# A change to a kernel

A Trainium2 kernel in raw Bass. Each change is traced through the code before it is run; then its result is given, and at the end why.

## The inputs

From the reference program:

~~~python
D_MODEL = 1024
BATCH = 1
SEQ = 512
DEPTH = 1
DEC_BATCH = 8
DEC_SEQ = 4
PAST_LEN = 4096
PAGE_SIZE = 128
S5_WIDTH = D_MODEL // 2
S5_GROUP = 16
S5_GROUPS = S5_WIDTH // S5_GROUP
S5_STATE = 64
CONV_WIDTH = D_MODEL // 2
CONV_K = 31
N_MEM = 256
XA_HEADS = 4
XA_HEAD_DIM = D_MODEL // 8
XA_WIDTH = XA_HEADS * XA_HEAD_DIM
N_BRANCH = 3
IN_WIDTH = S5_WIDTH + 2 * CONV_WIDTH + XA_WIDTH + N_BRANCH * D_MODEL
PEER_HEADS = 8
PEER_NKEYS = 128
PEER_N_EXPERTS = PEER_NKEYS * PEER_NKEYS
PEER_KEY_DIM = D_MODEL // 4
PEER_HALF = PEER_KEY_DIM // 2
PEER_TOPK = 16
PEER_BLOCK = 256
RMS_EPS = 1e-6
LN_EPS = 1e-5
kernel_name = 'hybrid_s5_conformer_memxattn_peer_step'
~~~

The reference program's inputs, by name, type and shape:

~~~text
x_prompt: float32 [1, 512, 1024]
x_sample: float32 [8, 4, 1024]
mem_prompt: float32 [1, 256, 1024]
state_ssm_re: float32 [1, 8, 32, 64]
state_ssm_im: float32 [1, 8, 32, 64]
state_conv: float32 [1, 8, 30, 512]
cache_mem_k: float32 [1, 8, 256, 4, 128]
cache_mem_v: float32 [1, 8, 256, 4, 128]
norm1_g: float32 [1, 1024]
w_in: float32 [1, 1024, 5120]
b_in: float32 [1, 5120]
s5_log_dt: float32 [1, 32]
s5_a_re: float32 [1, 32, 64]
s5_a_im: float32 [1, 32, 64]
s5_b_re: float32 [1, 32, 64, 16]
s5_b_im: float32 [1, 32, 64, 16]
s5_c_re: float32 [1, 32, 16, 64]
s5_c_im: float32 [1, 32, 16, 64]
s5_d: float32 [1, 32, 16]
s5_glu_w: float32 [1, 512, 512]
s5_glu_b: float32 [1, 512]
w_s5_proj: float32 [1, 512, 1024]
conv_dw_w: float32 [1, 31, 512]
conv_dw_b: float32 [1, 512]
conv_ln_g: float32 [1, 512]
conv_ln_b: float32 [1, 512]
w_conv_proj: float32 [1, 512, 1024]
mem_norm_g: float32 [1, 1024]
w_mem_k: float32 [1, 1024, 512]
w_mem_v: float32 [1, 1024, 512]
w_xa_proj: float32 [1, 512, 1024]
w_out: float32 [1, 1024, 1024]
norm2_g: float32 [1, 1024]
peer_w_q: float32 [1, 1024, 2048]
peer_sub_keys: float32 [1, 2, 128, 128]
peer_u: float32 [1, 16384, 1024]
peer_v: float32 [1, 16384, 1024]
final_norm_g: float32 [1024]
~~~

## The kernel

This version passes the check below. Parts that the changes do not touch are left out, as marked.

~~~python
from contextlib import ExitStack
import concourse.bass as bass
from concourse import mybir
F32 = mybir.dt.float32
I32 = mybir.dt.int32
U32 = mybir.dt.uint32
ALU = mybir.AluOpType
ACT = mybir.ActivationFunctionType
AX = mybir.AxisListType
P = 128
D = 1024
KD = D // P
HALF = 512 // P
# ... lines 14 to 28 left out
MEM = 256
# ... lines 30 to 104 left out
EXPERTS = ([(t, h) for t in range(3) for h in range(PH)] + [(4, 0), (4, 1)] + [(3, h) for h in range(PH)])
NJ = len(EXPERTS)
BLOCKS = [range(lo, hi) for lo, hi in ((0, 4), (4, 8), (8, 12), (12, 16), (16, 20), (20, 24), (24, 26), (26, 30),
                                       (30, NJ - 1), (NJ - 1, NJ))]
BLOCK_OF = {n: b for b, jobs in enumerate(BLOCKS) for n in jobs}
SPLIT = 10
def whole(n, j):
    return EXPERTS[n][0] == TILES or (n == NJ - 1 and j >= SPLIT)
def block_of(n, j):
    return BLOCK_OF[n] - int(n == NJ - 1 and j < SPLIT)
def vector_rows(n):
    return (15,) if n == NJ - 1 else ()
def groups_of(n):
    ends = (4, 8, 12, 16) if n < NJ - 1 else (4, 8, 10, 11, 12, 13, 14, 15, 16)
    return [range(lo, hi) for lo, hi in zip((0,) + ends, ends)]
GROUPS = [(n, r) for n in range(NJ) for r in groups_of(n)]
# ... lines 121 to 123 left out
for _n in range(NJ):
# ... lines 125 to 144 left out
def hybrid_step(nc, a, o):
    ctx = ExitStack()
    with ctx:
        def sem(name):
            return ctx.enter_context(nc.semaphore(name))
        R = 10496
# ... lines 151 to 191 left out
        memT = at(R + 24576, KD, MEM)
# ... lines 193 to 220 left out
        B8 = at(SM + 84, 2, G)
        A4 = at(SM + 148, G)
        B4 = at(SM + 180, G)
        dve_t = at(SM + 212, 2, 64)
        A64 = at(SM + 472, 2, G)
        B64 = at(SM + 536, 2, G)
        rcol = at(SM + 600, 2)
        mcol = at(SM + 634, 2)
        mx_b, nmx_b, asum_b, ars_b = (at(SM + 602 + 8 * i, 4, 2) for i in range(4))
        kT_b = at(22912, HEADS, MEM)
        vm_b = at(23936, 896), at(38144, P)
        def values_b(m, h):
            n = 512 * m + P * h
            return vm_b[0][:, n:n + P] if n < 896 else vm_b[1]
        def shares_b(b):
            return (qT, cact)[b][:, 0:2, 0:FIRST]
        h2sq = at(30976, KD, FIRST)
        xbT = at(44728, KD, FIRST)
        late_w = at(0, 4, 1024)
        kept_w = at(33024, 4, 1024)
        qbuf = at(4096, 2, 2, RQ)
        gsg_b = at(22912, 2, 3, REST)
        merged_b = at(44728, KD, REST)
        h2T_b = at(47032, KD, REST)
        h2sq_b = at(38328, KD, RQ)
        rcol_b = at(SM + 634, 3)
        xbT_b = at(6144, KD, RQ)
        ytile = at(6144, D)
        gf = at(23808, D)
        rings = at(12544, 4, 2 * D), at(24832, RING - 4, 2 * D)
        diag = at(37120, DIAGS, P)
        def row(g):
            i = g % RING
            return rings[0][:, i, :] if i < 4 else rings[1][:, i - 4, :]
        def xb(t):
            return at(10496 + 1024 * t if t < 2 else 38328 + 1024 * (t - 2), D)
        def h2(t):
            return at(42680 + 1024 * t if t < 2 else 20736 + 1024 * (t - 2), D)
        def sc(n):
            if n < 24:
                start = (6144 + 544 * n if n < 4 else 20736 + 544 * (n - 4) if n < 8 else 6144 + 544 * (n - 4) if n < 10
                         else 41592 + 544 * (n - 10) if n < 12 else 5632 + 256 * (n - 12) if n < 14
                         else 6144 + 544 * (n - 8) if n < 16 else 47032 + 256 * (n - 16))
            else:
                start = 9664 + 544 * (n - 24) if n < 26 else 44728 + 256 * (n - 26)
            return at(start, 2, P)
        S0 = 49440
        idx = at(S0, 8, TOPK).bitcast(U32)
        weight = at(S0 + 128, 8, TOPK)
        dots = at(S0 + 256, 2, TOPK)
        gel = at(S0 + 288, 2, TOPK)
        cv = at(S0 + 320, 4, TOPK)
        ce = at(S0 + 384, 4, TOPK)
        gate = ce
        esum = at(S0 + 448, 4)
        ers = at(S0 + 452, 4)
        tv = at(S0 + 456, 2, TOPK)
        tif = at(S0 + 488, 2, TOPK)
        tiu = at(S0 + 520, 2, TOPK).bitcast(U32)
        ciu = at(S0 + 552, TOPK).bitcast(U32)
        hlu = at(S0 + 568, 2, TOPK).bitcast(U32)
        hlf = at(S0 + 600, 2, TOPK)
        i12 = at(S0 + 632, 2, TOPK)
        top = at(S0 + 664, 1)
        cand = at(S0 + 672, 16, 16)
        eq = at(S0 + 928, 16, 16)
        Q0 = 50720
        fold = at(Q0 + 192, 32)
        fold64 = at(SM + 640, 64)
        fss, frs = at(Q0 + 226, 1), at(Q0 + 227, 1)
        fss_b = at(Q0 + 224, 1)
        iota16 = at(Q0 + 228, TOPK)
        def c(name, i=0, n=1):
            s = COLS[name][0] + i
            return const[:, s:s + n]
        consts_in, s5_in, x_in, mem_in, h0_in = (sem(n) for n in ("consts_in", "s5_in", "x_in", "mem_in", "h0_in"))
        w_in = [sem(f"w_in{i}") for i in range(WS)]
        full = [sem(f"full{i}") for i in range(4)]
        free = [sem(f"free{i}") for i in range(4)]
        made = sem("made")
        pool_step, dve_step, conv_step, scan_step, route_step = (sem(n) for n in (
            "pool_step", "dve_step", "conv_step", "scan_step", "route_step"))
        msq_ok, xsq_ok, rms_ok, m_ok, n_ok = (sem(n) for n in ("msq_ok", "xsq_ok", "rms_ok", "m_ok", "n_ok"))
        sums_ok, key_step = sem("squares_added"), sem("memory_keys_scaled")
        epad_ok, s5_scan_in = sem("epad_ok"), sem("s5_functions_ok")
        ain_zero, ain_ok, conv_out, mem_out, state_out = (sem(n) for n in (
            "ain_history_in", "ain_ok", "conv_out", "mem_out", "state_out"))
        t_zero, t_in = sem("t_zero"), sem("t_in")
        us_zero, ubuf_ok, u_ok, scan_ok, ybuf_ok, y_in = (sem(n) for n in (
            "us_zero", "ubuf_ok", "u_in_chunks", "scan_ok", "ybuf_ok", "y_in"))
        max_ok, p_ok, exp_ok = (sem(n) for n in ("max_ok", "p_ok", "samples_exp_ok"))
        swapped_in, q_zero, q_masked, p_zero, p_masked, first_q_out = (sem(n) for n in (
            "swapped_states_in", "q_zero", "q_masked", "p_zero", "p_masked", "first_query_out"))
        p_half = sem("first_half_masked")
        chunks_ok = sem("chunks_added")
        half_routed = sem("half_routed")
        kv_copied, bmax_ok, bp_ok = sem("memory_copied"), sem("late_max_ok"), sem("late_shares_ok")
        cin = [sem(f"cache_in{i}") for i in range(3)]
        c_used = [sem(f"cache_used{i}") for i in range(3)]
        zz_ok, zg_ok, lnx_ok, lsq_ok, lr_ok, cact_ok = (sem(n) for n in (
            "zz_ok", "zg_ok", "lnx_ok", "lsq_ok", "lr_ok", "cact_ok"))
        merged_ok, x2_in, h2T_ok, h2sq_ok, square_sums, rcol_ok, xbT_ok, first_q, gf_in, iota_ok = (sem(n) for n in (
            "merged_ok", "x2_in", "h2T_ok", "h2sq_ok", "square_sums", "rcol_ok", "xbT_ok", "first_query", "gf_in", "iota_ok"))
        h2sq_added = sem("h2sq_added")
        routed, cdiff, cexp = (sem(n) for n in ("routed", "cdiff", "cexp"))
        row_in = [sem(f"row_in{i}") for i in range(RING)]
        u_used, gel_ok, w_ok, diag_ok, gate_ok = (sem(n) for n in ("u_used", "gel_ok", "w_ok", "diag_ok", "gate_ok"))
        v_used = [sem("v_used_by_pe"), sem("v_used_by_dve")]
        slot_free = sem("slot_free")
        acc_step, acc_ok, fsq_ok, fms_ok, frt_ok, yt_ok, yt_out = (sem(n) for n in (
            "acc_step", "acc_ok", "fsq_ok", "fms_ok", "frt_ok", "yt_ok", "yt_out"))
        bank_full = [sem(f"bank_full{i}") for i in range(4)]
        bank_free = [sem(f"bank_free{i}") for i in range(4)]
        late_in = [sem(f"late_w_in{i}") for i in range(4)]
        kept_in = [sem(f"kept_w_in{i}") for i in range(4)]
        x2b_in, mergeb_ok, h2sqb_ok, h2rb_ok, rcolb_ok, xbTb_ok = (sem(n) for n in (
            "x2b_in", "mergeb_ok", "h2sqb_ok", "h2rb_ok", "rcolb_ok", "xbTb_ok"))
        block = ctx.enter_context(nc.Block())
        def pair(name):
            return pairs[JOB[name][0]]
        def filled(eng, name):
            p, n = JOB[name]
            eng.wait_ge(full[p], n + 1)
            return pairs[p]
        def emptied(eng, name):
            p, n = JOB[name]
            eng.wait_ge(free[p], n + 1)
        def drained(name):
            return free[JOB[name][0]]
        def bank(name):
            i = BANK[name][0]
            return pairs[2 + i // 2][:, i % 2, :]
        def bank_filled(eng, name):
            i, n = BANK[name]
            eng.wait_ge(bank_full[i], n + 1)
            return bank(name)
        def bank_emptied(eng, name):
            i, n = BANK[name]
            eng.wait_ge(bank_free[i], n + 1)
        def bank_drained(name):
            return bank_free[BANK[name][0]]
        def flat(p, n=TOK):
            return p.rearrange("p a b -> p (a b)")[:, 0:n]
        def two(p):
            return p[:, :, 0:HT]
        def one_bank(p):
            return p[:, 0, 0:FIRST]
        def grouped(p, lo, hi):
            return [p[:, i // 7, 72 * (i % 7):72 * (i % 7) + 72] for i in range(hi - lo)]
        def halves(v):
            return v.rearrange("p (a b) -> p a b", a=2)
        def utq(j):
            v = ut[:, j, :]
            return (v[:, 0:SEQ].rearrange("p (j c) -> p j c", j=L),
                    v[:, SEQ:].rearrange("p (t b) -> p t b", t=NT))
# ... lines 376 to 382 stand in the diff
                    before = LOADED_BEFORE[name]
                    sp.wait_ge(full[before % 4], before // 4 + 1)
                sp.dma_start(wring[:, s, 0:k * P], src).then_inc(w_in[s], 16)
            def cache(lo, hi):
                for n in range(lo, hi):
                    if n >= 3:
                        sp.wait_ge(c_used[n % 3], n // 3)
                    src = a["cache_k"][n] if n < NB else a["cache_v"][n - NB]
                    sp.dma_start(cring[:, n % 3, :], src).then_inc(cin[n % 3], 16)
            def gates(lo, hi):
                for n in range(lo, hi):
                    load(GATES[n], a["w_in"][16 + 8 * (n % 3) + n // 3])
# ... lines 395 to 400 stand in the diff
                if j == 1:
                    sp.dma_start(s5p, a["s5_pack"]).then_inc(s5_in, 16)
            sp.dma_start(h0.rearrange("p a b c -> p (a b c)"), a["h0"]).then_inc(h0_in, 16)
            for j in range(4):
                load(f"u{j}", a["w_in"][j])
            for j in range(4):
                load(f"ag{j}", a["w_in"][8 + j])
                load(f"ai{j}", a["w_in"][4 + j])
            for j in range(4):
                load(f"q{j}", a["w_in"][12 + j])
            gates(0, 2)
            filled(sp, "T")
            cache(0, 3)
            gates(2, 7)
            cache(3, 11)
            gates(7, 22)
            cache(11, 16)
            gates(22, 24)
            for j in range(4):
                load(f"glu{j}", a["glu_w"][j], HALF)
            def products(lo, hi):
                for n in PRODUCTS[lo:hi]:
                    q, b = int(n[1]), int(n[3])
                    load(n, a["proj"][b][q], HALF)
            products(0, 5)
            filled(sp, "glu3")
            products(5, 8)
            sp.dma_start(h2T, a["x_t"][:, :, 0:FIRST]).then_inc(x2_in, 16)
            products(8, 12)
            sp.dma_start(kT_b, kT).then_inc(kv_copied, 16)
            products(12, 14)
            for m, v in enumerate(vm_b):
                sp.dma_start(v, vm.rearrange("p a b -> p (a b)")[:, 896 * m:896 + P * m]).then_inc(kv_copied, 16)
            products(14, 18)
            sp.dma_start(h2T_b, a["x_t"][:, :, FIRST:]).then_inc(x2b_in, 16)
            products(18, 3 * KD)
            for j in range(8):
                load(f"o{j}", a["w_out"][j])
            def late_load(name, src, k=KD):
                m = BANK_LOADS.index(name)
                if m < 4:
                    before = JOB_NUMBER[f"o{m + 2}"]
                    sp.wait_ge(full[before % 4], before // 4 + 1)
                elif m < 6:
                    sp.wait_ge(first_q, m - 1)
                else:
                    bank_filled(sp, BANK_LOADS[m - 4])
                sp.dma_start(late_w[:, m % 4, 0:k * P], src).then_inc(late_in[m % 4], 16)
            def kept_loads():
                sp.wait_ge(lnx_ok, 2 * HALF - 1)
                for i in range(4):
                    sp.dma_start(kept_w[:, i, :], a["peer_q"][2 + i]).then_inc(kept_in[i], 16)
            for h in range(PH):
                if h == 1:
                    kept_loads()
                for b in range(2):
                    if f"Aq{h}.{b}" not in KEPT:
                        late_load(f"Aq{h}.{b}", a["peer_q"][2 * h + b])
            for q in range(KD):
                for b in range(3):
                    late_load(f"g{q}.{b}", a["w_in"][16 + 8 * b + q])
                    late_load(f"p{q}.{b}", a["proj"][b][q], HALF)
            for j in range(KD):
                late_load(f"w{j}", a["w_out"][j])
            sp.wait_ge(mergeb_ok, 2 * KD)
            sp.dma_start(gf, a["final_g"].partition_broadcast(P)).then_inc(gf_in, 16)
            for h in range(PH):
                for b in range(2):
                    late_load(f"q{h}.{b}", a["peer_q"][2 * h + b])
            for n, t in enumerate((0, 1, 2, 4, 3)):
                sp.wait_ge(yt_ok, n + 1)
                rows = P if t < TILES else NB * NT
                if t == 3:
                    break
                sp.dma_start(o["y"][t * P:t * P + rows, :], ytile[0:rows, :]).then_inc(yt_out, 16)
            for half in range(2):
                sp.wait_ge(yt_ok, TILES + 1 + half)
                cols = slice(512 * half, 512 * half + 512)
                sp.dma_start(o["y"][3 * P:4 * P, cols], ytile[:, cols]).then_inc(yt_out, 16)
            sp.wait_ge(yt_out, 16 * (TILES + 2))
            sp.wait_ge(conv_out, 16 * (1 + HALF))
            sp.wait_ge(mem_out, 32)
            sp.wait_ge(state_out, 32)
        @block.gpsimd
        def _(pool):
# ... lines 486 to 540 left out
            for g in range(TOPK * NJ):
# ... lines 542 to 561 left out
        def _(pe):
# ... lines 563 to 595 left out
            def keys_of_memory(j):
                w = loaded(f"k{j}")
                ps = begin(f"k{j}")
                for k in range(KD):
                    if j == 0:
                        pe.wait_ge(m_ok, k + 1)
                    mm = pe.matmul(ps[:, 0, 0:MEM], w[:, k, :], memT[:, k, :], start=(k == 0), stop=(k == KD - 1))
# ... lines 603 to 617 left out
            for j in range(4):
# ... lines 619 to 622 left out
                for m in range(2):
                    for k in range(KD):
                        mm = pe.matmul(ps[:, m, (j - 1) * P:(j + 1) * P], memT[:, k, m * P:(m + 1) * P],
# ... lines 626 to 944 left out
                            mm = pe.matmul(ps[:, MEM * h:MEM * (h + 1)], qT[:, 2 * b + h, t * P:(t + 1) * P],
                                           kT_b[:, 2 * b + h, :], start=True, stop=True)
                            if h == 1:
                                mm.then_inc(bank_full[BANK[name][0]], 1)
                            yield
                            continue
                        for m in range(2):
                            part = share[:, h, P * m:P * (m + 1)]
                            if stage == "t":
                                n = 2 * h + m
                                mm = pe.transpose(ps[:, P * n:P * (n + 1)], part, ident)
                            else:
                                mm = pe.matmul(ps[:, P * h:P * (h + 1)], values_b(m, 2 * b + h), part,
                                               start=(m == 0), stop=(m == 1))
                            if h == 1 and m == 1:
                                mm.then_inc(bank_full[BANK[name][0]], 1)
                            yield
            def rest_of_trunk():
                for h in range(EARLY_HEADS, PH):
                    yield from first_heads(h, h + 1)
                    if h == 3:
                        yield from late_attention(2, "a")
                    if h == 4:
                        yield from late_attention(2, "t")
                    if h == 5:
                        yield from late_attention(2, "o")
                        yield from late_attention(3, "a")
                    if h == 6:
                        yield from late_attention(3, "t")
                for q in range(KD):
                    for b in range(3):
                        yield from dense(f"g{q}.{b}", nT[:, :, FIRST:], KD)
                        if (q, b) == (0, 2):
                            yield from late_attention(3, "o")
                            for k in range(2):
                                bank_emptied(pe, f"bo3.{k}")
                        yield from dense(f"p{q}.{b}", (zg, cact, qT)[b][:, :, FIRST:], HALF)
                for _ in range(8):
                    yield
                pe.wait_ge(mergeb_ok, 2 * KD)
                for j in range(KD):
                    yield from dense(f"w{j}", merged_b, KD)
                for _ in range(4):
                    yield
                for t in range(2, 5):
                    yield from turned(f"ht{t}.0", h2T_b, t, P if t < TILES else NB * NT, 4)
                for b in range(2):
                    yield from dense_query(0, b)
                yield from late_squares()
                for t in range(2, 5):
                    yield from turned(f"ht{t}.1", h2T_b, t, P if t < TILES else NB * NT, KD)
                for _ in range(4):
                    yield
                for t in range(2, 5):
                    for b in range(2):
                        yield from turned(f"xt{t}.{b}", xbT_b, t, P, KD)
                for h in range(PH):
                    for b in range(2):
                        if h + 1 < PH:
                            yield from dense_query(h + 1, b)
                    if h + 1 == PH:
                        for _ in range(15):
                            yield
                    for b in range(2):
                        ps = begin_bank(f"s{h}.{b}")
                        bank_emptied(pe, f"q{h}.{b}")
                        for t in range(3):
                            mm = pe.matmul(ps[:, t * P:(t + 1) * P], qbuf[:, h % 2, b, t * P:(t + 1) * P],
                                           keys[:, b, :], start=True, stop=True)
                            if t == 2:
                                mm.then_inc(bank_full[BANK[f"s{h}.{b}"][0]], 1)
                            yield
            def dense_query(h, b):
                yield from dense(f"q{h}.{b}", xbT_b[:, :, 0:REST], KD, None if h else xbTb_ok)
            late = rest_of_trunk()
            for p in range(2):
                emptied(pe, f"xt{p}")
            for n in range(NJ):
                rows = P if EXPERTS[n][0] < TILES else 32
                mine = [j for j in range(TOPK) if j not in vector_rows(n)]
# ... lines 1025 to 1031 stand in the diff
                    if j in mine:
                        g = TOPK * n + j
                        nth = V_USERS[g][1]
                        begun = g == 0 or block_of((g - 1) // TOPK, (g - 1) % TOPK) != b
                        ended = g == TOPK * NJ - 2 or block_of((g + 1) // TOPK, (g + 1) % TOPK) != b
                        if begun and b >= 2:
                            pe.wait_ge(acc_step, b - 1)
                        pe.wait_ge(diag_ok, nth)
                        d, v = diag[:, (nth - 1) % DIAGS, :], row(g)[:, D:]
                        for h in range(2):
                            if whole(n, j):
                                mm = pe.matmul(acc[0:rows, h, :], d[:, 0:rows], v[:, h * 512:(h + 1) * 512],
                                               start=begun, stop=ended)
                                continue
                            for r in range(2):
                                own, put = slice(64 * r, 64 * r + 64), slice(64 * ((r + h) % 2), 64 * ((r + h) % 2) + 64)
                                mm = pe.matmul(acc[put, r, :], d[own, 0:64], v[own, h * 512:(h + 1) * 512],
                                               start=begun, stop=ended)
                        mm.then_inc(v_used[0], 1)
                    for _ in range(late_matmuls(j)):
                        next(late, None)
        @block.scalar
# ... lines 1054 to 1059 stand in the diff
                act.activation(xsq[:, k, :], nT[:, k, :], ACT.Square).then_inc(xsq_ok, 1)
            def key_out(j):
                ps = filled(act, f"k{j}")
                act.activation(kT[:, j, :], ps[:, 0, 0:MEM], ACT.Copy).then_inc(drained(f"k{j}"), 1)
            for j in range(3):
                key_out(j)
            emptied(act, "ssx")
            act.activation(xr, xr, ACT.Sqrt).then_inc(rms_ok, 1)
            emptied(act, "ssm")
            act.activation(mr, mr, ACT.Sqrt)
            act.activation(mcol, mcol, ACT.Sqrt).then_inc(rms_ok, 1)
            act.wait_ge(s5_in, 16)
            act.activation(at(tab, G), s5p[:, 0:G], ACT.Tanh, scale=1.0 / 16).then_inc(s5_scan_in, 1)
            key_out(3)
            act.wait_ge(epad_ok, 1)
            act.activation(at(tab + 288 * 2, 288), at(tab + 288 * 2, 288), ACT.Tanh, scale=0.5).then_inc(s5_scan_in, 1)
            act.activation(at(tab + 288 * 3, 288), at(tab, 288), ACT.Sin)
            act.activation(at(tab + 288 * 4, 288), at(tab + 288, 288), ACT.Sin)
            act.activation(at(tab + 2304, G), at(tab + 2304, G), ACT.Sin, scale=0.5).then_inc(s5_scan_in, 1)
            act.wait_ge(consts_in, 16)
            ps = filled(act, "v")
            act.wait_ge(key_step, 1)
            act.activation(vm[:, 0, :], ps[:, 0, :], ACT.Copy, scale=mcol[:, 0:1])
            act.activation(vm[:, 1, :], ps[:, 1, :], ACT.Copy, scale=mcol[:, 1:2]).then_inc(drained("v"), 1)
            hist = ain[:, :, ARUN:].rearrange("p c (b k) -> p c b k", b=NB)
            def glu_input(j):
                ps = filled(act, f"ag{j}")
                if j >= 2:
                    act.wait_ge(ain_ok, j - 1)
                act.activation(halves(sg[:, j % 2, :]), two(ps), ACT.Sigmoid, bias=c("b_in", 8 + j)
                               ).then_inc(drained(f"ag{j}"), 1)
                ps = filled(act, f"ai{j}")
                act.activation(ain[:, j, PAD:PAD + HT], ps[:, 0, 0:HT], ACT.Identity, bias=c("b_in", 4 + j))
                act.activation(ain[:, j, PAD + HT:ARUN], ps[:, 1, 0:SEQ - HT], ACT.Identity, bias=c("b_in", 4 + j))
                act.activation(hist[:, j, :, PAD:], ps[:, 1, SEQ - HT:HT].rearrange("p (b t) -> p b t", b=NB),
                               ACT.Identity, bias=c("b_in", 4 + j)).then_inc(drained(f"ai{j}"), 1)
            def gates(lo, hi):
                for n in range(lo, hi):
                    ps = filled(act, GATES[n])
                    act.activation(gsg[:, n, :], one_bank(ps), ACT.Sigmoid, bias=c("b_in", 16 + 8 * (n % 3) + n // 3)
                                   ).then_inc(drained(GATES[n]), 1)
            for j in range(4):
                ps = filled(act, f"u{j}")
                dst = utq(j)
                act.activation(dst[0][:, :, 0:HT // L], ps[:, 0, 0:HT].rearrange("p (c j) -> p j c", j=L),
                               ACT.Identity, bias=c("b_in", j))
                act.activation(dst[0][:, :, HT // L:NC], ps[:, 1, 0:SEQ - HT].rearrange("p (c j) -> p j c", j=L),
                               ACT.Identity, bias=c("b_in", j))
                act.activation(dst[1], ps[:, 1, SEQ - HT:HT].rearrange("p (b t) -> p t b", b=NB),
                               ACT.Identity, bias=c("b_in", j)).then_inc(drained(f"u{j}"), 1)
            glu_input(0)
            glu_input(1)
            ps = filled(act, "TT")
            act.activation(turned_T, flat(ps, 1024), ACT.Copy).then_inc(drained("TT"), 1)
            def turned_functions(b):
                ps = flat(filled(act, f"ET{b}"), 1024).rearrange("p (g n) -> p g n", g=8)
                act.activation(ET[:, 8 * b:8 * b + 8, :], ps, ACT.Copy).then_inc(drained(f"ET{b}"), 1)
            turned_functions(0)
            ps = flat(filled(act, "T"), 1024).rearrange("p (g o) -> p o g", o=32)
            last = Tm[:, L - 1]
            act.activation(last, ps[:, 0:CG, :], ACT.Copy).then_inc(drained("T"), 1)
            act.wait_ge(t_zero, 1)
            emptied(act, "T")
            for i in range(L - 1):
                act.dma_start(Tm[0:CG * (i + 1), i], last[CG * (L - 1 - i):, :]).then_inc(t_in, 16)
            for b in range(1, 4):
                if b == 2:
                    act.wait_ge(ubuf_ok, 16)
                turned_functions(b)
            glu_input(2)
            for i, (lo, hi) in enumerate(PARTS):
                ps = filled(act, f"z0{i}")
                for k in range(0, hi - lo, 7):
                    n = min(7, hi - lo - k)
                    part = ps[:, k // 7, 0:72 * n].rearrange("p (g n) -> p g n", g=n)
                    act.activation(Z[:, 0, lo + k:lo + k + n, NB + 1:], part[:, :, 0:NC], ACT.Copy)
                    ins = act.activation(zs[:, lo + k:lo + k + n, :], part[:, :, NC:], ACT.Copy)
                ins.then_inc(drained(f"z0{i}"), 1)
            for i in range(3):
                emptied(act, f"z0{i}")
# ... lines 1140 to 1395 left out
            for g in range(TOPK * NJ):
                n, j = g // TOPK, g % TOPK
                k = GROUP_OF[n, j]
                if j == GROUPS[k][1][0]:
                    gelu_of(k)
                    if g == TOPK * NJ - 1:
# ... lines 1402 to 1412 left out
                if j == (2 if n else 7) and n + 1 < NJ:
# ... lines 1414 to 1428 left out
        def _(dve):
# ... lines 1430 to 1436 left out
            for k in range(KD):
                dve.wait_ge(msq_ok, k + 1)
                ts(memT[:, k, :], memT[:, k, :], c("gm", k), None, ALU.mult).then_inc(m_ok, 1)
# ... lines 1440 to 1908 left out
            def add_block(b):
                n = BLOCKS[b][-1]
                last = TOPK * n + TOPK - 1 + (SPLIT if n == NJ - 2 else 0)
# ... lines 1912 to 1936 left out
                        link(dve.reciprocal(ars_b[:, n, :], asum_b[:, n, :]))
                        share = shares_b(b)
                        tt(share, share, ars_b[:, n, :].unsqueeze(2).to_broadcast([P, 2, MEM]), ALU.mult
                           ).then_inc(bp_ok, 1)
                for q in range(KD):
                    dst = merged_b[:, q, :]
                    for b in range(3):
                        yield PLACE[f"p{q}.{b}"] + 6
                        bank_emptied(dve, f"g{q}.{b}")
                        ps = bank_filled(dve, f"p{q}.{b}")
                        g = gsg_b[:, q % 2, b, :]
                        tt(g if b else dst, g, ps[:, 0:REST], ALU.mult).then_inc(bank_drained(f"p{q}.{b}"), 1)
                        if b:
                            bank_emptied(dve, f"p{q}.{b}")
                            dve.wait_ge(mergeb_ok, 2 * q + b - 1)
                            bank_emptied(dve, f"p{q}.0")
                            tt(dst, dst, g, ALU.add).then_inc(mergeb_ok, 1)
                for j in range(KD):
                    yield PLACE[f"w{j}"] + 8
                    if j == 0:
                        dve.wait_ge(x2b_in, 16)
                    ps = bank_filled(dve, f"w{j}")
                    tt(h2T_b[:, j, :], ps[:, 0:REST], h2T_b[:, j, :], ALU.add).then_inc(bank_drained(f"w{j}"), 1)
                    bank_emptied(dve, f"w{j}")
                    ts(xbT_b[:, j, 0:REST], h2T_b[:, j, :], c("g2", j), None, ALU.mult)
                    ts(xbT_b[:, j, REST:].rearrange("p (r t) -> p r t", r=3),
                       h2T_b[:, j, FIRST:].unsqueeze(1).to_broadcast([P, 3, 32]), c("g2", j), None, ALU.mult
                       ).then_inc(xbTb_ok, 1)
                yield PLACE["sq"] + 8
                ps = bank_filled(dve, "sq")
                ts(rcol_b, ps[:, 0:12].rearrange("p (t c) -> p t c", t=3)[:, :, 0], 1.0 / D, RMS_EPS, ALU.mult, ALU.add
                   ).then_inc(bank_drained("sq"), 1)
                yield PLACE["sq"] + 10
                dve.wait_ge(h2rb_ok, 1)
                dve.reciprocal(rcol_b, rcol_b).then_inc(rcolb_ok, 1)
            late = rest_of_trunk()
            due = next(late)
            finished = 0
            def scores_in(n):
                t, h = EXPERTS[n]
                for b in range(2):
                    if t < 2:
                        bank_emptied(dve, f"As{h}.{b}")
                    elif t < TILES:
                        bank_emptied(dve, f"s{h}.{b}")
                    else:
                        for k in range(4):
                            bank_emptied(dve, f"s{4 * h + k}.{b}")
            route_first()
            dve.wait_ge(rcol_ok, 2)
            link(dve.reciprocal(rcol, rcol))
            dve.sem_inc(rcol_ok, 1)
            for t in range(2):
                emptied(dve, f"ht{t}")
                emptied(dve, f"xt{t}")
            def first_routes():
                for n in range(1, LAG + 1):
                    yield from route(n)
            def mean_of(t):
                rows = P if t < TILES else NB * NT
                dve.wait_ge(fsq_ok, finished + 1)
                ts(frs[0:rows, :], fss[0:rows, :], 1.0 / D, RMS_EPS, ALU.mult, ALU.add).then_inc(fms_ok, 1)
            def scaled(t):
                rows = P if t < TILES else NB * NT
                dve.wait_ge(frt_ok, finished + 1)
                link(dve.reciprocal(frs[0:rows, :], frs[0:rows, :]))
                stt(ytile[0:rows, :], h2(t)[0:rows, :], frs[0:rows, 0:1], gf[0:rows, :], ALU.mult, ALU.mult
                    ).then_inc(yt_ok, 1)
            for n in range(NJ):
                ways = first_routes() if n == 0 else route(n + LAG) if n + LAG < NJ else iter(())
                for j in range(TOPK):
                    dot(n, j)
                    k = 4 * n + j // GROUP
                    if j % GROUP == 0 and k and (n < NJ - 1 or j <= 8):
                        weigh(k - 1)
                    if n == NJ - 1 and j >= 8 and j == GROUPS[GROUP_OF[n, j]][1][-1]:
                        weigh(GROUP_OF[n, j])
                    if n == 0 and j == GROUP - 1:
                        gates(0)
                    for _ in range(2 if n else 5 if j >= GROUP else 0):
# ... lines 2017 to 2023 stand in the diff
                    if n in FINISH:
                        if j == 8:
                            if not finished:
                                dve.wait_ge(gf_in, 16)
                            dve.wait_ge(acc_step, BLOCK_OF[n - 1])
                            dve.sem_inc(acc_ok, 1)
                        if j == 12:
                            mean_of(FINISH[n])
                        if j == 15:
                            scaled(FINISH[n])
                            finished += 1
                for _ in ways:
                    pass
            last = TOPK * NJ - 1
            dve.wait_ge(v_used[0], V_USERS[last - 1][1])
            dve.wait_ge(w_ok, len(GROUPS))
            for half in range(2):
                cols = slice(512 * half, 512 * half + 512)
                stt(h2(3)[:, cols], row(last)[:, D + 512 * half:D + 512 * half + 512], weight[:, (NJ - 1) % 8, 15:16],
                    pairs[BLOCK_OF[NJ - 1] % 2][:, half, :], ALU.mult, ALU.add).then_inc(acc_ok, 1)
            dve.wait_ge(fsq_ok, finished + 2)
            ts(frs, fss, fss_b, D * RMS_EPS, ALU.add, ALU.add).then_inc(fms_ok, 1)
            dve.wait_ge(frt_ok, finished + 1)
            link(dve.reciprocal(frs, frs))
            for half in range(2):
                cols = slice(512 * half, 512 * half + 512)
                stt(ytile[:, cols], h2(3)[:, cols], frs, gf[:, cols], ALU.mult, ALU.mult).then_inc(yt_ok, 1)
OUTS = (("y", (TOK, D)), ("ssm_p", (P, G)), ("ssm_s", (P, G, NB)), ("conv_p", (P, HALF, PAD)),
        ("conv_s", (P, HALF, NB, PAD)), ("mem_k", (P, HEADS, MEM)), ("mem_v", (P, 2, 512)))
def kernel(x_prompt, x_sample, mem_prompt, state_ssm_re, state_ssm_im, state_conv,
           cache_mem_k, cache_mem_v, norm1_g, w_in, b_in, s5_log_dt, s5_a_re, s5_a_im,
           s5_b_re, s5_b_im, s5_c_re, s5_c_im, s5_d, s5_glu_w, s5_glu_b, w_s5_proj,
           conv_dw_w, conv_dw_b, conv_ln_g, conv_ln_b, w_conv_proj, mem_norm_g,
           w_mem_k, w_mem_v, w_xa_proj, w_out, norm2_g, peer_w_q, peer_sub_keys,
           peer_u, peer_v, final_norm_g):
    import numpy as np
    import concourse.bacc as bacc
    from concourse.bass_utils import run_bass_kernel_spmd
    def cols(v):
        return np.asarray(v).reshape(-1, P).T
    def blocks(w):
        w = np.asarray(w)
        k, m = w.shape
        return np.ascontiguousarray(w.reshape(k // P, P, m // P, P).transpose(2, 1, 0, 3)).reshape(m // P, P, k)
    def stack(re, im):
        re, im = np.asarray(re), np.asarray(im)
        return np.concatenate([np.moveaxis(re, 1, 0), np.moveaxis(im, 1, 0)], 0)
    x = np.concatenate([np.asarray(x_prompt)[0], np.asarray(x_sample).reshape(NB * NT, D)], 0)
    conv_w = np.asarray(conv_dw_w)[0].T.reshape(HALF, P, TAPS).transpose(1, 0, 2).reshape(P, HALF * TAPS)
    keys = np.asarray(peer_sub_keys)[0].transpose(2, 0, 1).reshape(P, 2 * P)
    d_rows = np.tile(np.asarray(s5_d)[0].T, (L, 1))
    consts = np.concatenate([cols(b_in[0]), cols(norm1_g[0]), cols(mem_norm_g[0]), cols(norm2_g[0]),
                             cols(s5_glu_b[0]), conv_w, cols(conv_dw_b[0]), cols(conv_ln_g[0]),
                             cols(conv_ln_b[0]), d_rows, keys], 1)
    br, bi, cr, ci = (np.asarray(v)[0] for v in (s5_b_re, s5_b_im, s5_c_re, s5_c_im))
    cr, ci = cr.transpose(0, 2, 1), ci.transpose(0, 2, 1)
    ar, ai = np.asarray(s5_a_re)[0], np.asarray(s5_a_im)[0]
    s5 = np.concatenate([np.tile(np.asarray(s5_log_dt), (P, 1)), stack(ar, ar), stack(ai, ai)]
                        + [stack(*v).reshape(P, G * CG) for v in ((br, bi), (bi, br), (cr, ci), (ci, cr))], 1)
    hr, hi = (np.asarray(v)[0].transpose(1, 2, 0) for v in (state_ssm_re, state_ssm_im))
    given = {
        "x_t": x.T.reshape(KD, P, TOK).transpose(1, 0, 2),
        "mem_t": np.asarray(mem_prompt)[0].T.reshape(KD, P, MEM).transpose(1, 0, 2),
        "consts": consts, "s5_pack": s5,
        "h0": np.stack([stack(hr, hi), stack(hi, hr)], 1).reshape(P, 2 * G * NB),
        "conv_hist": np.asarray(state_conv)[0].transpose(2, 0, 1).reshape(HALF, P, NB, PAD).transpose(1, 0, 2, 3),
        "cache_k": np.asarray(cache_mem_k)[0].transpose(0, 3, 2, 1).reshape(NB, P, HEADS * MEM),
        "cache_v": np.asarray(cache_mem_v)[0].reshape(NB, 2, P, 512).transpose(0, 2, 1, 3).reshape(NB, P, 1024),
        "w_in": blocks(w_in[0]), "w_mem_k": blocks(w_mem_k[0]), "w_mem_v": blocks(w_mem_v[0]),
        "glu_w": blocks(s5_glu_w[0]),
        "proj": np.stack([blocks(w[0]) for w in (w_s5_proj, w_conv_proj, w_xa_proj)]),
        "w_out": blocks(w_out[0]), "peer_q": blocks(peer_w_q[0]),
        "peer_uv": np.concatenate([np.asarray(peer_u)[0], np.asarray(peer_v)[0]], 1),
        "final_g": np.asarray(final_norm_g),
    }
    nc = bacc.Bacc("TRN2", target_bir_lowering=False, num_devices=1)
    given = {f"in_{k}": np.ascontiguousarray(v) for k, v in given.items()}
    a = {k[3:]: nc.dram_tensor(k, v.shape, mybir.dt.from_np(v.dtype), kind="ExternalInput").ap()
         for k, v in given.items()}
    o = {k: nc.dram_tensor(f"out_{k}", shape, F32, kind="ExternalOutput").ap() for k, shape in OUTS}
    hybrid_step(nc, a, o)
    got = run_bass_kernel_spmd(nc, [given], core_ids=[0]).results[0]
    y, sp, ss, cp, cs, mk, mv = (np.asarray(got[f"out_{k}"]) for k, _ in OUTS)
    def rows(v):
        return v[0:N], v[N:P]
    pr, pi = (v.T.reshape(1, 1, G, N) for v in rows(sp))
# ... lines 2110 to 2115 left out
~~~

## The check

Each version is built for the chip and then run in the instruction-level simulator with its race detector on. The run must end, and the outputs must be finite and agree with the reference within bounds. A version can fail by a data race, a semaphore race, a deadlock, NaN or inf, wrong values, a read of memory that it has not written, or a refusal by the build. The simulator fills memory that was never written with NaN and refuses most reads of bytes that still belong to an earlier tile.

## Change 1, to the kernel above

~~~diff
--- before.py
+++ after.py
@@ -376,7 +376,7 @@
         @block.sync
         def _(sp):
             sp.dma_start(const, a["consts"]).then_inc(consts_in, 16)
-            sp.dma_start(memT, a["mem_t"]).then_inc(mem_in, 16)
+            sp.dma_start(memT[:, 0:HALF, :], a["mem_t"][:, 0:HALF, :]).then_inc(mem_in, 16)
             def load(name, src, k=KD):
                 s, n = LOAD[name]
                 if n:
@@ -395,6 +395,8 @@
             for j in range(4):
                 load(f"k{j}", a["w_mem_k"][j])
                 if j == 0:
+                    sp.dma_start(memT[:, HALF:, :], a["mem_t"][:, HALF:, :]).then_inc(mem_in, 16)
+                if j == 1:
                     sp.dma_start(nT, a["x_t"]).then_inc(x_in, 16)
             for j in range(4):
                 load(f"v{j}", a["w_mem_v"][j])
@@ -1025,7 +1027,7 @@
                 for j in range(TOPK):
                     b = block_of(n, j)
                     acc = pairs[b % 2]
-                    if n == NJ - 1 and j == 13:
+                    if n == NJ - 1 and j == 12:
                         pe.wait_ge(acc_step, b)
                         for h in range(2):
                             pe.matmul(acc[:, h, :], ident, h2(3)[:, h * 512:(h + 1) * 512], start=False, stop=False)
@@ -1054,6 +1056,8 @@
         def _(act):
             act.wait_ge(mem_in, 16)
             for k in range(KD):
+                if k == HALF:
+                    act.wait_ge(mem_in, 32)
                 act.activation(msq[:, k, :], memT[:, k, :], ACT.Square).then_inc(msq_ok, 1)
             act.wait_ge(x_in, 16)
             for k in range(KD):
@@ -2017,7 +2021,7 @@
                         next(ways, None)
                     while due is not None and due <= TOPK * n + j:
                         due = next(late, None)
-                    if j == (12 if n == NJ - 1 else 10) and n and n == BLOCKS[BLOCK_OF[n]][0]:
+                    if j == (11 if n == NJ - 1 else 10) and n and n == BLOCKS[BLOCK_OF[n]][0]:
                         add_block(BLOCK_OF[n] - 1)
                     if j == 12 and n + 1 < NJ:
                         gates(n + 1)
~~~

### Trace

1. The hunks in order.
 - `@@376`: the one load of `memT` (KD=8 planes) becomes a load of planes 0 to 3 (HALF=4), with `mem_in` +16.
 - `@@395`: planes 4 to 7 load after `k0`, again with `mem_in` +16. The `nT` load moves from after `k0` to after `k1`.
 - `@@1025`: PE adds `h2(3)` through `ident` at j=12 instead of 13.
 - `@@1054`: ACT gains `wait_ge(mem_in, 32)` at k=4.
 - `@@2017`: DVE calls `add_block` at j=11 instead of 12 in the last job.

2. The shapes of the split load. `memT = at(R + 24576, KD, MEM)` is [128, 8, 256], and `given["mem_t"]` is [128, 8, 256]. Each half is 128 x 4 x 256 on both sides. The two halves cover planes 0-3 and 4-7 once each, with a contiguous last dim. SBUF partitions come from dim 0. Both operands are legal, and no plane is left unwritten.

3. SP order after the change: const, memT low (`mem_in` +16), `load("k0")`, memT high (`mem_in` +16), `load("k1")`, `nT`. Could `load("k0")` hold the high half back until the low half has landed? `load` takes `s, n = LOAD[name]` and waits only under `if n:`, on `full[before % 4]`. The first load into slot 0 has no earlier job to wait for: `k0` is the first matmul job whose weights are loaded. A wait there could not be on a matmul that comes later. No `sp.wait_ge(mem_in, ...)` stands between the two DMAs. Both are therefore in flight together on one semaphore.

4. ACT trips. Before k=0, `act.wait_ge(mem_in, 16)`, then `Square` of plane 0, `msq_ok`=1. k=3 reads plane 3. At k=4 the wait is for 32, and k=7 reads plane 7. What can make up the first 16? The Trainium skill's DMA page says that a DMA's semaphore counts up to 16 SDMA engines that finish independently, and that a wait for 16 with two DMAs in flight on one semaphore can pass on a mix of both. With k = 16 engines per half, 12 increments of the low half and 4 of the high half make 16. Four engines' share of planes 0-3 may still be on its way while ACT reads `memT[:, 0, :]`.

5. Does one queue save it? The same page states that completion is not FIFO per issuing engine. An engine that serves both DMAs posts its low increment before its high one, but another engine may still lag on the low half. The wait at 16 is thus one that different increments can meet. The wait at 32 is sound: it is the total. The original code had one increment of 16 and one wait of 16, so this fault comes in with the split.

6. Readers behind ACT. DVE: `dve.wait_ge(msq_ok, k + 1)` then scales `memT[:, k, :]` in place and increments `m_ok`; PE waits `m_ok, k + 1` for `k0`. For k=4..7 these follow the wait at 32. For k=0..3 they inherit the weak wait at 16, and the in-place write could even meet a late DMA write of planes 0-3. This is a consequence of step 4.

7. `nT` after `k1`: ACT waits `x_in, 16` before `xsq`, and `x_in` has one DMA. A later issue delays only. `load("k1")` depends at most on an earlier job, and the early memory jobs need `memT`, which does not depend on `nT` in the printed lines. No cycle is visible.

8. The tail. In the last job n=NJ-1, `block_of` gives 8 for j<10 and 9 for j>=10. `add_block(8)` has last = 16(NJ-2)+15+10, which is row j=9 of the last job. Is that row's weight issued before DVE waits at j=11? Group (8,10) is weighed at j=9, in a line above the `add_block` call, and group 11 at j=11. The call therefore waits only for rows already weighed. The diag writer is left out.

9. PE at j=12 waits `acc_step` 9, then adds `h2(3)` into `pairs[1]` with start=False. The block began at j=10 with start=True, and `whole` is true for j>=10, so every column of both banks is written on all rows first. PE rows j<=9 precede this wait, so DVE's wait on them can be met, and the `acc_step` it raises frees PE. `h2(3)` is not written again after block 8 until the later `stt`, which reads the bank after `v_used`. This pair of moves is consistent in the printed lines; the body of `add_block` is partly left out.

10. Ranking. The first and only fault found is `mem_in`: the wait for 16 is met by increments of either of two unordered DMAs, right at the start of the kernel. It holds on every schedule as a missing order, whatever data the run sees. The tail moves close. The forecast is a semaphore race on `mem_in`, with the data race on `memT` behind it.

Verdict before the run: it fails with a semaphore race (chance of passing: 8 in 100).

### Result

The version failed with a semaphore race.

~~~text
SemaphoreRace: Activation (I-8410) waits for semaphore $103 mem_in >= 16, which can be met by SP (I-53) (incremented it to 16) and also by SP (I-55) (incremented it to 32): on hardware the wait may pass after either.
~~~

## Trying a fix

Steps 4 and 5 already found this. In the message, Activation's wait is `act.wait_ge(mem_in, 16)`; SP's I-53, which brings `mem_in` to 16, is the load of planes 0 to 3, and I-55, which brings it to 32, is the load of planes 4 to 7. A repair can count the halves apart.

~~~diff
--- before.py
+++ after.py
@@ -299,4 +299,5 @@
         free = [sem(f"free{i}") for i in range(4)]
         made = sem("made")
+        mem_high_in = sem("mem_high_in")
         pool_step, dve_step, conv_step, scan_step, route_step = (sem(n) for n in (
             "pool_step", "dve_step", "conv_step", "scan_step", "route_step"))
@@ -396,5 +397,5 @@
                 load(f"k{j}", a["w_mem_k"][j])
                 if j == 0:
-                    sp.dma_start(memT[:, HALF:, :], a["mem_t"][:, HALF:, :]).then_inc(mem_in, 16)
+                    sp.dma_start(memT[:, HALF:, :], a["mem_t"][:, HALF:, :]).then_inc(mem_high_in, 16)
                 if j == 1:
                     sp.dma_start(nT, a["x_t"]).then_inc(x_in, 16)
@@ -1058,5 +1059,5 @@
             for k in range(KD):
                 if k == HALF:
-                    act.wait_ge(mem_in, 32)
+                    act.wait_ge(mem_high_in, 16)
                 act.activation(msq[:, k, :], memT[:, k, :], ACT.Square).then_inc(msq_ok, 1)
             act.wait_ge(x_in, 16)
~~~

Each half then has its own semaphore with one increment of 16 and one wait for 16, so neither wait can pass on the other half's engines. DVE and PE follow through `msq_ok` and `m_ok`. One more semaphore is taken from the 256 on the core, of which some are reserved, and the exact count is not printed. A left-out wait on `mem_in`, or a fault in the earlier `add_block`, could still show; the printed tail looks consistent. Chance of passing: 87 in 100.

The patched version passed the check.

The pass confirms that counting the halves apart removes the race, and that the semaphores still suffice with one more; the patched version was not run on a chip. The patch cures the fault and keeps both halves in flight together, so apart from one more semaphore it gives up nothing. The later `nT` load and the two tail moves passed only together with the rest, so none of the three is proven alone.

## Why change 1 failed

The deciding rule comes from the Trainium skill's DMA page: a DMA's increments come from up to 16 engines that finish independently, so early completions of a second DMA in flight can fill the count of the first. A chip would be harmed: ACT may square bytes of planes 0 to 3 that have not landed, and DVE then scales those planes in place. Before the change, a single DMA raised `mem_in` to 16, which protected the same wait.

The trace in hindsight. The forecast before the run was right; steps 3 to 5 decided it, and they hold. Step 3's account of `load("k0")` rests partly on the left-out `LOAD` tables: it infers that `n` is 0 for the first load. The message agrees in effect, since it shows that nothing orders the second increment after the wait. Steps 7 to 9 rest partly on left-out lines: the body of `add_block`, the diag writer and the job tables. The pass of the patched version, which keeps the later `nT` load and both tail moves, settles those doubts for the simulator only. The in-place write meeting a late DMA write, in step 6, was not run separately; it follows from the same weak wait.

To carry over. When one load is split into two DMAs, check whether both raise one semaphore while a reader waits for a partial count; unless the first is known complete before the second is issued, give each its own semaphore or let the reader wait for the total.
